# A change to a kernel

A Trainium2 kernel in raw Bass. Each change is traced through the code before it is run; then its result is given, and at the end why.

## The inputs

From the reference program:

~~~python
D_MODEL = 2048
BATCH = 1
SEQ = 256
DEPTH = 2
DEC_BATCH = 8
DEC_SEQ = 4
PAST_LEN = 2048
PAGE_SIZE = 128
PLE_DIM = 256
CONV_W = 4
CHUNK = 64
EPS = 1e-6
GDN_HEAD = 128
GDN_QK_HEADS = D_MODEL // GDN_HEAD
GDN_V_HEADS = 2 * GDN_QK_HEADS
GDN_REP = GDN_V_HEADS // GDN_QK_HEADS
GDN_QK_W = GDN_QK_HEADS * GDN_HEAD
GDN_V_W = GDN_V_HEADS * GDN_HEAD
GDN_CONV_DIM = 2 * GDN_QK_W + GDN_V_W
GDN_IN = GDN_CONV_DIM + GDN_V_W + 2 * GDN_V_HEADS
SSD_D_INNER = 2 * D_MODEL
SSD_HEAD = 64
SSD_HEADS = SSD_D_INNER // SSD_HEAD
SSD_STATE = 128
SSD_GROUPS = 8
SSD_HPG = SSD_HEADS // SSD_GROUPS
SSD_GN = SSD_GROUPS * SSD_STATE
SSD_CONV_DIM = SSD_D_INNER + 2 * SSD_GN
SSD_IN = SSD_D_INNER + SSD_CONV_DIM + SSD_HEADS
SSD_NORM_GROUP = SSD_D_INNER // SSD_GROUPS
N_GDN_LAYERS = (DEPTH + 1) // 2
N_SSD_LAYERS = DEPTH // 2
kernel_name = "gdn_mamba2_hybrid_decode_step"
~~~

The reference program's inputs, by name, type and shape:

~~~text
x_prompt: float32 [1, 256, 2048]
x_sample: float32 [8, 4, 2048]
state_gdn: float32 [1, 8, 32, 128, 128]
cache_gdn_conv: float32 [1, 8, 3, 8192]
state_ssd: float32 [1, 8, 64, 64, 128]
cache_ssd_conv: float32 [1, 8, 3, 6144]
p_prompt: float32 [2, 1, 256, 256]
p_sample: float32 [2, 8, 4, 256]
norm_w: float32 [2, 2048]
gdn_w_in: float32 [1, 2048, 12352]
gdn_conv_w: float32 [1, 4, 8192]
gdn_A_log: float32 [1, 32]
gdn_dt_bias: float32 [1, 32]
gdn_norm_w: float32 [1, 128]
gdn_w_out: float32 [1, 4096, 2048]
ssd_w_in: float32 [1, 2048, 10304]
ssd_conv_w: float32 [1, 4, 6144]
ssd_conv_b: float32 [1, 6144]
ssd_A_log: float32 [1, 64]
ssd_dt_bias: float32 [1, 64]
ssd_D: float32 [1, 64]
ssd_norm_w: float32 [1, 4096]
ssd_w_out: float32 [1, 4096, 2048]
ple_w_proj: float32 [2, 256, 2048]
ple_w_gate: float32 [2, 2048, 2048]
ple_norm_w: float32 [2, 2048]
final_norm_w: float32 [2048]
~~~

## The kernel

This version passes the check below. Parts that the changes do not touch are left out, as marked.

~~~python
from contextlib import ExitStack
import concourse.bass as bass
from concourse import mybir
F32 = mybir.dt.float32
F32R = mybir.dt.float32r
ALU = mybir.AluOpType
ACT = mybir.ActivationFunctionType
AXIS = mybir.AxisListType
P = 128
D_MODEL = 2048
KT = D_MODEL // P
SEQ = 256
DEC_B, DEC_T = 8, 4
NS = DEC_B * DEC_T
T = SEQ + NS
CH = 128
NC = SEQ // CH
CONV_W = 4
PRE = CONV_W - 1
# ... lines 20 to 23 left out
GV = 2 * GH
SG, SH = 8, 64
HPG = SH // SG
SX = HPG // 2
HD = 64
UP, UC, US = PRE, PRE + SEQ, PRE + SEQ + PRE * DEC_B
UW = US + NS
CW = PRE + PRE * DEC_B
PC_G = 4 * (PRE * DEC_B + CONV_W)
PC_S = 6 * (PRE * DEC_B + CONV_W + 1)
# ... lines 34 to 36 left out
T_GPRO = 0
T_GLOOP = T_GPRO + 6
# ... lines 39 to 51 left out
C_NORM, C_PLE, C_FINAL, C_GNORM = 0, 32, 64, 80
C_GDT, C_GA, C_SDT, C_SA = 81, 82, 83, 84
C_SND = 85
# ... lines 55 to 61 stand in the diff
K_BM = 10
K_ROW = 16
K_SEL = 32
K_I8 = 64
N_CST = 11
def bc(ap, axis, n):
    a = ap.unsqueeze(axis)
    shape = list(a.shape)
    shape[axis] = n
    return a.to_broadcast(shape)
# ... lines 72 to 85 left out
    def link(self, ins):
        self.n += 1
        ins.then_inc(self.sem, 1)
        self.eng.wait_ge(self.sem, self.m * self.per + (self.base + self.n))
def build(nc, weights, x_in, p_in, prm_in, cst_in, gpack, spack, gstate, sstate,
          y_out, gconv_out, sconv_out, gst_p, gst_s, sst_p, sst_s,
          g_rows, s_rows, h_spill, G_DVE, G_ACT, S_DVE, S_ACT):
    with ExitStack() as ctx:
        def sb(name, shape, dt=F32):
            return ctx.enter_context(nc.sbuf_tensor(name, shape, dt))
        def sem(name):
            return ctx.enter_context(nc.semaphore(name))
# ... lines 98 to 104 left out
        cst = sb("cst", [P, N_CST, P])
# ... lines 106 to 108 left out
        arena = sb("arena", [P, ARENA])
        psj = [ctx.enter_context(nc.psum_tensor(f"psj{i}", [P, 512], F32)) for i in range(2)]
        psA, psB, psC, psD, psE, psF = (
            ctx.enter_context(nc.psum_tensor(f"ps{c}", [P, 512], F32)) for c in "ABCDEF")
        def carve(sizes):
            out, at = {}, 0
# ... lines 115 to 131 left out
        gU = ga["U"].rearrange("p (i u) -> p i u", i=4)
        gCR = ga["CR"].rearrange("p (i t) -> p i t", i=4)
# ... lines 134 to 137 left out
        gpc = ga["pc"].rearrange("p (h c) -> p h c", h=2)
        gpc_cache = [gpc[:, n, 0:48].rearrange("p (i c) -> p i c", i=2) for n in range(2)]
        gpc_tap = [gpc[:, n, 48:56].rearrange("p (i c) -> p i c", i=2) for n in range(2)]
        gco = ga["co"].rearrange("p (i c) -> p i c", i=4)
# ... lines 142 to 166 left out
        HRG = arena[:, ARENA - 9 * T:ARENA].rearrange("p (k t) -> p k t", k=9)
        sa = carve([("U", 6 * UW), ("CV", 6 * T), ("R2", HPG * T), ("RP", SX * 224), ("pc", PC_S),
# ... lines 169 to 172 left out
        sU = sa["U"].rearrange("p (i u) -> p i u", i=6)
        sCV = sa["CV"].rearrange("p (i t) -> p i t", i=6)
        sR2 = sa["R2"].rearrange("p (h t) -> p h t", h=HPG)
        sRP = sa["RP"].rearrange("p (i c) -> p i c", i=SX)
        spc = sa["pc"].rearrange("p (i c) -> p i c", i=6)
        spc_norm, spc_D = sa["ND"][:, 0:SX], sa["ND"][:, SX:2 * SX]
        sco = sa["co"].rearrange("p (i c) -> p i c", i=6)
        scc = sa["cc"].rearrange("p (k c j) -> p k c j", k=3, c=NC)
# ... lines 181 to 183 left out
        sX = sa["X"].rearrange("p (c h d) -> p c h d", c=NC, h=HPG)
        sXD = sa["XD"].rearrange("p (h d) -> p h d", h=HPG)
        sCB = sa["CB"].rearrange("p (c t) -> p c t", c=NC)
# ... lines 187 to 195 left out
        sS1 = hf[:, 4096:4608]
# ... lines 197 to 208 left out
        half_done = sem("half_done")
        took_act = sem("took_act")
# ... lines 211 to 216 left out
        def S(name):
            if name not in sems:
                sems[name] = sem(name)
            return sems[name]
# ... lines 221 to 258 left out
        def _(pe):
# ... lines 260 to 312 left out
            def gdn_mix(m, e, more):
# ... lines 314 to 445 left out
                if e == 41:
# ... lines 447 to 449 left out
                    for j in range(2):
                        for c in range(NC):
                            at = j * SEQ + c * CH
# ... lines 453 to 471 left out
            for n in range(4):
                for c in range(NC):
                    src = HRG[0:GV, (7, 6, 4, 5)[n], c * CH:(c + 1) * CH]
                    at = (n * NC + c) * GV
                    mm = pe.transpose(psD[:, at:at + GV], src, ident[0:GV, 0:GV])
            for n in range(5):
                src = HRG[0:GV, (7, 6, 4, 8, 5)[n], SEQ:T]
# ... lines 479 to 522 left out
            def ple(tp, te, xp, xe, td, ta, hs, es, hq):
                for i in range(KT):
# ... lines 525 to 529 left out
                    for kt in range(PLE_K):
                        if i == 0:
                            pe.wait_ge(xl_ready, xp + kt + 1)
                        at = (2 * i + kt) % 8
# ... lines 534 to 545 left out
                col_sum(psB[:, 0:T], dSQ[:, (KT - 1) % 2, :], start=False, stop=True).then_inc(S("ess"), 1)
                def add_sum(i, k):
                    pe.wait_ge(S("hsq"), i * 2 + (hq + k - 1))
                    col_sum(psA[:, 0:T], dSQ[:, k, :], start=False, stop=False).then_inc(S("hss"), 1)
# ... lines 550 to 553 left out
                for k in range(2, 4):
                    pe.wait_ge(took_act, ta + k - 1)
# ... lines 556 to 558 left out
                    col_sum(psA[:, 0:T], dSQ[:, k % 2, :], start=(k == 2), stop=False).then_inc(S("hss"), 1)
                with pe.Fori(2, KT // 2) as i:
                    for k in range(2):
                        pe.wait_ge(took_act, i * 2 + (ta + k - 1))
# ... lines 563 to 565 left out
                for k in range(2):
                    pe.wait_ge(S("hsq"), hq + 15 + k)
                    col_sum(psA[:, 0:T], dSQ[:, k, :], start=False, stop=(k == 1)).then_inc(S("hss"), 1)
            out_proj(T_O1, X0["ob1"], TD_O1, 4)
            ple(T_P1, T_E1, X0["p1"], X0["e1"], TD_P1, TA_E1, 16, 0, 16)
            def ssd_mix(m, e):
                if e == 21:
                    pe.wait_ge(S("s_cv"), m + 1)
                    pe.wait_ge(S("s_yd"), m + 1)
                    for c in range(NC):
                        pe.transpose(psA[:, c * P:(c + 1) * P], sCV[:, 0, c * CH:(c + 1) * CH], ident)
                        bank = (psB, psC)[c]
                        for i in range(SX):
                            pe.transpose(bank[:, i * P:(i + 1) * P], sCV[:, 2 + i, c * CH:(c + 1) * CH], ident)
# ... lines 580 to 586 stand in the diff
                    for b in range(DEC_B):
                        g = b % 4
                        mm = pe.matmul(psE[NS * g:NS * g + NS, :], sCM[:, 1, b, :], sS[:, b, :, :],
                                       start=(b < 4), stop=(b >= 4))
                    mm.then_inc(S("s_ro"), 1)
                if e == 29:
                    pe.wait_ge(S("s_roc"), m + 1)
                    for r in range(2):
                        pe.transpose(psF[:, 256 + r * P:256 + (r + 1) * P], sCM[:, 0, 4 * r:4 * r + 4, :], ident)
                    for i in range(SX):
# ... lines 597 to 603 stand in the diff
                for c in range(NC):
                    if e == (31, 39)[c]:
                        pe.wait_ge(S("s_w"), m * 2 + c + 1)
                        for i in range(SX):
                            for j in range(2):
                                mm = pe.matmul((psB, psC)[c][HD * j:HD * j + HD, i * P:(i + 1) * P],
                                               sX[:, c, 2 * i + j, :], sDT[:, 2 * i + j, :], start=True, stop=True)
                        mm.then_inc(S("s_y"), 1)
                if e == 35:
                    pe.wait_ge(S("s_s1"), m + 1)
                    for i in range(SX):
                        mm = pe.matmul(psD[:, i * P:(i + 1) * P], sS1[:, i * P:(i + 1) * P],
                                       sCV[:, 1, CH:2 * CH], start=True, stop=True)
                    mm.then_inc(S("s_off"), 1)
                    pe.wait_ge(S("s_xd"), m * 2 + 2)
                    pe.matmul(psA[:, :], sBT[:, 1, :], sa["XD"], start=True, stop=True).then_inc(S("s_s"), 1)
# ... lines 620 to 640 left out
            for k in range(7):
# ... lines 642 to 644 left out
                if k == 4:
                    pe.wait_ge(S("s_hrows"), 1)
                    for n in range(3):
                        for c in range(NC):
                            src = HRG[0:SH, (4, 6, 5)[n], c * CH:(c + 1) * CH]
                            at = (n * NC + c) * SH
# ... lines 651 to 670 left out
        def _(act):
            ao = Order(act, act_order)
            def upper(m, per, hc):
# ... lines 674 to 676 left out
                act.activation(wh[:, hc % 4], ring[:, hc % 4], ACT.Copy).then_inc(wh_ready, 1)
# ... lines 678 to 682 left out
            def split_x(src, n, t0):
                if t0:
                    act.wait_ge(half_done, 2 * t0)
                for kt in range(n):
                    act.activation(xh[:, kt, :], src(kt), ACT.Copy).then_inc(xh_ready, 1)
            def normed_x(base, t0, t_next):
# ... lines 689 to 693 left out
                for kt in range(KT):
# ... lines 695 to 697 left out
                    act.activation(xh[:, kt, :], dTM[:, kt % 2, :], ACT.Copy).then_inc(xh_ready, 1)
            def softplus_rows(n, dtc, ac, tile_t, pre, took):
                tile_wait(0, 0, tile_t)
                act.activation(HRG[0:n, 0, :], psj[tile_t % 2][0:n, 0:T], ACT.Identity,
                               bias=prm[0:n, dtc:dtc + 1]).then_inc(took_act, 1)
                ahead(0, 0, tile_t + 2)
                act.wait_ge(took_act, took + 1)
                ao.link(act.activation(HRG[0:n, 1, :], HRG[0:n, 0, :], ACT.Abs))
                act.activation(small[0:n, 2:3], prm[0:n, ac:ac + 1], ACT.Exp)
                act.activation(HRG[0:n, 1, :], HRG[0:n, 1, :], ACT.Exp, scale=-1.0).then_inc(S(pre + "exp"), 1)
# ... lines 708 to 711 left out
                act.wait_ge(S(pre + "cum"), 1)
                act.activation(HRG[0:n, 8, :], HRG[0:n, 6, :], ACT.Exp)
                act.activation(HRG[0:n, 5, :], HRG[0:n, 1, :], ACT.Exp).then_inc(S(pre + "eg"), 1)
# ... lines 715 to 720 stand in the diff
                if kt >= 2:
                    act.wait_ge(S("hss"), kt - 1)
                act.activation(dSQ[:, kt % 2, :], h[:, kt, :], ACT.Square).then_inc(S("hsq"), 1)
            ahead(0, 0, 0)
            normed_x(0, 0, 1)
            act.dma_start(h_spill, h[:, :, :]).then_inc(S("spill"), 16)
# ... lines 727 to 732 stand in the diff
                act.dma_start(gpc[:, 1, :], gpack[m, 1]).then_inc(S("g_pv_in"), 16)
            def g_load_states(m):
                act.dma_start(hf[:, 0:2048], gstate[m]).then_inc(S("g_st_in"), 16)
            def g_decays(m):
                act.wait_ge(S("g_dtx"), m + 1)
                act.wait_ge(S("g_r_in"), m * 16 + 16)
                for c in range(NC):
                    for j in range(2):
                        act.activation(gDT[:, 2 * c + j, :], gR[:, j, 0, c * CH:(c + 1) * CH], ACT.Relu,
                                       bias=gcc[:, 1, c, j:j + 1], scale=-1.0)
                for j in range(2):
                    ins = act.activation(gDTS[:, j, :], gR[:, j, 0, SEQ:T], ACT.Relu, bias=gscc[:, 1, j:j + 1],
                                         scale=-1.0)
                ao.link(ins)
                act.activation(ga["DT"], ga["DT"], ACT.Exp, scale=-1.0).then_inc(S("g_dte"), 1)
            def g_load_qk(m):
                act.dma_start(gpc[:, 0, :], gpack[m, 0]).then_inc(S("g_pq_in"), 16)
            def g_qk_silu(m):
                act.wait_ge(S("g_convq"), m + 1)
                act.dma_start(gconv_out[m, 0], gco[:, 0:2, :]).then_inc(S("g_cq_out"), 16)
                act.activation(gCR[:, 0:2, :], gCR[:, 0:2, :], ACT.Silu).then_inc(S("g_qk"), 1)
                act.wait_ge(S("g_qk"), m + 1)
                act.activation(gSQ[:, :, :], gCR[:, 0:2, :], ACT.Square).then_inc(S("g_sq"), 1)
            def g_qk_sums(m):
                act.wait_ge(S("g_ss"), m + 1)
                act.activation(ga["OS"][:, 6:10], psB[:, 0:4], ACT.Copy, scale=float(P))
                act.activation(ga["OS"][0:NS, 10:12], psB[0:NS, 4:6], ACT.Copy, scale=float(P)) \
# ... lines 760 to 766 stand in the diff
            softplus_rows(GV, C_GDT, C_GA, 2, "g_", TA_G + 2)
            g_qk_silu(0)
            softplus_log(GV, "g_")
            tile_wait(0, 0, 3)
            act.activation(HRG[0:GV, 7, :], psj[1][0:GV, 0:T], ACT.Sigmoid).then_inc(took_act, 1)
# ... lines 772 to 774 left out
            act.activation(ga["OR"][:, 6:12], ga["OS"][:, 6:12], ACT.Sqrt, bias=eps_c, scale=1.0 / P) \
# ... lines 776 to 779 left out
                .then_inc(S("g_rows_out"), 16)
            take(4, 2)
# ... lines 782 to 788 stand in the diff
            act.activation(ccol[:, 0:256], psD[:, 0:256], ACT.Copy)
            act.activation(ga["sc"], psD[:, 256:256 + 5 * GV], ACT.Copy).then_inc(S("g_ccolc"), 1)
            g_decays(0)
            def gdn_body(m, full):
                per = 6 if full else 0
                zt = T_GLOOP + 2 if full else T_GEND
                def take_z(j):
                    tile_wait(m if full else 0, per, zt + j)
                    act.activation(gZS[:, j, :], psj[(zt + j) % 2][:, 0:T], ACT.Silu).then_inc(took_act, 1)
                def up(n):
                    upper(m if full else 0, 2 * per, 2 * (T_GLOOP if full else T_GEND) + n)
# ... lines 800 to 808 left out
                if full:
                    tile_wait(m, per, T_GLOOP)
                    take_u(0, gU)(psj[T_GLOOP % 2]).then_inc(took_act, 1)
# ... lines 812 to 821 left out
                if full:
                    tile_wait(m, per, T_GLOOP + 1)
                    take_u(1, gU)(psj[(T_GLOOP + 1) % 2]).then_inc(took_act, 1)
# ... lines 825 to 827 left out
                act.wait_ge(S("g_convv"), m + 1)
                act.dma_start(gconv_out[m, 1], gco[:, 2:4, :]).then_inc(S("g_cv_out"), 16)
                if full:
                    g_load_v(m + 1)
                act.activation(gCR[:, 2:4, :], gCR[:, 2:4, :], ACT.Silu).then_inc(S("g_cv"), 1)
# ... lines 833 to 835 left out
                for c in range(NC):
                    for j in range(2):
                        u = 2 * c + j
                        act.activation(gVB[:, u, :], psB[:, u * P:(u + 1) * P], ACT.Copy,
                                       scale=gcc[:, 0, c, j:j + 1])
                for j in range(2):
                    ins = act.activation(gVBS[:, j, :], psF[0:NS, j * P:(j + 1) * P], ACT.Copy,
                                         scale=gscc[0:NS, 0, j:j + 1])
# ... lines 844 to 848 left out
                def values(c):
# ... lines 850 to 852 left out
                    for j in range(2):
                        ins = act.activation(gVND[:, 2 * c + j, :], psC[:, j * P:(j + 1) * P], ACT.Copy,
                                             scale=gcc[:, 3, c, j:j + 1])
                    ins.then_inc(S("g_vnd"), 1)
                for j in range(2):
                    ins = act.activation(gOT[:, j, :], psD[NS:2 * NS, j * P:(j + 1) * P], ACT.Copy,
                                         scale=gscc[NS:2 * NS, 3, j:j + 1])
# ... lines 860 to 863 left out
                for j in range(2):
                    ins = act.activation(gVNDS[:, j * P:(j + 1) * P], psA[:, j * P:(j + 1) * P], ACT.Copy,
                                         scale=gscc[:, 4, j:j + 1])
# ... lines 867 to 870 left out
                act.activation(ga["S1"], psE[:, 0:2 * P], ACT.Copy).then_inc(S("g_s1"), 1)
# ... lines 872 to 888 left out
                act.activation(ga["OR"], ga["OS"], ACT.Sqrt, bias=eps_c, scale=1.0 / P).then_inc(S("g_rs2"), 1)
# ... lines 890 to 893 left out
                act.dma_start(gst_s[m], hf[:, 0:2048]).then_inc(S("g_st_out"), 16)
                up(12)
# ... lines 896 to 902 stand in the diff
                act.wait_ge(S("g_sp_out"), m * 16 + 16)
                act.wait_ge(S("g_cv_out"), m * 16 + 16)
                if full:
# ... lines 906 to 912 stand in the diff
                gdn_body(m, True)
            ao.leave(GH - 1)
            gdn_body(GH - 1, False)
            act.dma_start(h[:, :, :], h_spill).then_inc(S("h_back"), 16)
            def dense(t0, src):
                split_x(src, KT, t0)
# ... lines 919 to 923 left out
            def ple(tp, te, es, hq, hbase, td, end):
# ... lines 925 to 937 left out
                def gate(i, k):
                    act.wait_ge(half_done, i * 4 + 2 * (te + k) + 2)
                    act.wait_ge(S("hnew"), i * 2 + (hq - 16 + k - 1)) if hq - 16 + k - 1 > 0 else None
                    act.activation(dSG[:, k % 2, :], psj[(te + k) % 2][:, 0:T], ACT.Sigmoid).then_inc(took_act, 1)
# ... lines 942 to 977 left out
            def s_load_rows(m):
                act.dma_start(sa["R2"].rearrange("p (h t) -> p h t", h=HPG),
                              s_rows[m].rearrange("h c -> (h c)").partition_broadcast(P)
                              .rearrange("p (h c) -> p h c", h=HPG)[:, :, 0:T]).then_inc(S("s_r_in"), 16)
# ... lines 982 to 986 left out
            def s_load_pack(m):
                act.dma_start(sa["pc"], spack[m]).then_inc(S("s_pc_in"), 16)
# ... lines 989 to 1002 left out
            for k in range(1, 7):
                tile_wait(0, 0, T_SPRO + k)
                take_u(k - 1, sU)(psj[(T_SPRO + k) % 2]).then_inc(took_act, 1)
                ahead(0, 0, T_SPRO + k + 2)
                if k == 3:
# ... lines 1008 to 1011 left out
                    act.dma_start(sr[:, T + 160:T + 192], HRG[0:SH, 4, SEQ:T]).then_inc(S("s_rows_out"), 16)
# ... lines 1013 to 1018 left out
                if k == 5:
                    act.wait_ge(S("s_ccol"), 1)
                    act.activation(ccol[:, 0:384], psA[:, 0:384], ACT.Copy).then_inc(S("s_ccolc"), 1)
            def ssd_body(m, full):
# ... lines 1023 to 1026 left out
                def took(k):
                    tile_wait(mt, per, t0 + k)
                    bank = psj[(t0 + k) % 2]
                    if k in u_of:
                        take_u(u_of[k], sU)(bank).then_inc(took_act, 1)
                    if k in z_of:
                        act.activation(sZS[:, z_of[k], :], bank[:, 0:T], ACT.Silu).then_inc(took_act, 1)
# ... lines 1034 to 1036 left out
                def decays(c):
                    for hh in range(HPG):
                        ins = act.activation(sDT[:, hh, :], sR2[:, hh, c * CH:(c + 1) * CH], ACT.Relu,
                                             bias=scc[:, 1, c, hh:hh + 1], scale=-1.0)
                    ins.then_inc(S("s_dtx"), 1)
                    act.wait_ge(S("s_dtx"), m * 2 + c + 1)
                    act.activation(sa["DT"], sa["DT"], ACT.Exp, scale=-1.0).then_inc(S("s_dt"), 1)
# ... lines 1044 to 1055 stand in the diff
                act.activation(sEGc, sR2[:, :, SEQ - 1], ACT.Exp)
                act.activation(sEGb, sR2[:, :, T - DEC_B:T], ACT.Exp)
                act.wait_ge(S("s_decx"), m + 1)
                act.activation(sa["DEC"], sa["DEC"], ACT.Exp).then_inc(S("s_dec"), 1)
                decays(0)
                if full:
                    act.wait_ge(S("s_cv"), m + 1)
                    s_load_pack(m + 1)
                took(2)
                act.wait_ge(S("s_ro"), m + 1)
                act.activation(sRO, psE[:, :], ACT.Copy).then_inc(S("s_roc"), 1)
                act.wait_ge(S("s_s"), m * 2 + 1)
                act.activation(sS1, psA[:, :], ACT.Copy).then_inc(S("s_s1"), 1)
                took(3)
                act.wait_ge(S("s_y"), m * 2 + 1)
                decays(1)
                act.activation(sYT[:, :, 0:CH], psB[:, :].rearrange("p (i t) -> p i t", i=SX), ACT.Copy) \
                    .then_inc(S("s_y0"), 1)
                took(4)
                act.wait_ge(S("s_xt"), m + 1)
                act.activation(sXT, psE[:, :], ACT.Copy).then_inc(S("s_xtc"), 1)
                act.wait_ge(S("s_s2"), m + 1)
                act.dma_start(sst_p[m], sS1).then_inc(S("s_sp_out"), 16)
                act.dma_start(sconv_out[m], sa["co"]).then_inc(S("s_co_out"), 16)
                if full:
                    s_load_rows(m + 1)
                took(5)
                s_states_out(m, 0)
                took(6)
# ... lines 1085 to 1088 left out
                act.activation(sa["ZS"], sa["YT"], ACT.Square).then_inc(S("s_sq"), 1)
# ... lines 1090 to 1094 left out
                act.activation(sTMr, psE[:, 0:T], ACT.Sqrt, bias=eps_c, scale=1.0 / (SX * P)).then_inc(S("s_root"), 1)
# ... lines 1096 to 1100 left out
                    took(9)
                s_states_next(m, 2, full)
                s_states_next(m, 3, full)
# ... lines 1104 to 1110 stand in the diff
            ao.leave(SG - 1)
            ssd_body(SG - 1, False)
            act.dma_start(h[:, :, :], h_spill).then_inc(S("h_back"), 16)
# ... lines 1114 to 1118 left out
            act.activation(dRS, psA[:, 0:T], ACT.Sqrt, bias=eps_c, scale=1.0 / D_MODEL).then_inc(S("n_root"), 1)
# ... lines 1120 to 1124 left out
        def _(dve):
# ... lines 1126 to 1151 left out
            def gate_rows(n, pre):
# ... lines 1153 to 1155 left out
                dve.tensor_scalar(H[:, 4, :], H[:, 2, :], -1.0, None, ALU.add).then_inc(S(pre + "w1"), 1)
# ... lines 1157 to 1191 left out
            def conv_tap(U, CV, n, tap, cache, co, j):
                if j == 0:
                    do.link(dve.tensor_copy(U[:, :, UC:US], cache))
                    dve.tensor_copy(co[:, :, 0:PRE], U[:, :, UC - PRE:UC])
                    dve.tensor_copy(co[:, :, PRE:CW], U[:, :, UW - PRE * DEC_B:UW])
                for i in range(n):
                    for dst, a, w in (((0, SEQ), j, SEQ), ((SEQ, T), UC + DEC_B * j, NS)):
                        out, src = CV[:, i, dst[0]:dst[1]], U[:, i, a:a + w]
                        if j == 0:
                            ins = dve.tensor_scalar(out, src, tap(i, j), None, ALU.mult)
                        else:
                            ins = dve.scalar_tensor_tensor(out, src, tap(i, j), out, ALU.mult, ALU.add)
                return ins
            def conv(U, CV, n, tap, cache, co, ready):
                for j in range(CONV_W):
                    ins = conv_tap(U, CV, n, tap, cache, co, j)
                    if j < CONV_W - 1:
                        do.link(ins)
                ins.then_inc(ready, 1)
            def gdn_qk_conv(m, took):
                dve.wait_ge(S("g_pq_in"), m * 16 + 16)
                dve.wait_ge(took_act, took)
# ... lines 1214 to 1220 left out
            def take_out(t0, k):
                dve.wait_ge(half_done, 2 * (t0 + k) + 2)
                dve.tensor_copy(Y[:, k, :], psj[(t0 + k) % 2][:, 0:T]).then_inc(took_dve, 1)
# ... lines 1224 to 1240 left out
            def gdn_body(m, full):
                dve.wait_ge(S("g_tok"), m + 1)
                kk = bc(psC[:, 0:256].rearrange("p (c t) -> p c t", c=NC), 2, 2)
                qk = bc(psC[:, 256:512].rearrange("p (c t) -> p c t", c=NC), 2, 2)
                do.link(dve.tensor_tensor(u4(gAT[:, :, :]), u4(gAT[:, :, :]), kk, ALU.mult))
                do.link(dve.tensor_tensor(gP[:, :, :], gAT[:, :, :], bc(cst[:, K_M1, :], 1, 4), ALU.mult))
                dve.tensor_tensor(gDE[:, 1], bc(ident, 1, 4), gP[:, :, :], ALU.subtract) \
# ... lines 1248 to 1250 left out
                do.link(dve.tensor_tensor(gATS[:, :, :], gATS[:, :, :], bc(gTS, 1, 2), ALU.mult))
                dve.tensor_tensor(gQKS[:, :, :], gDTS[0:NS], bc(psE[0:NS, 0:NS], 1, 2), ALU.mult)
                dve.tensor_tensor(gNS[:, :, :], bc(ident[0:NS, 0:NS], 1, 2), gATS[:, :, :], ALU.subtract) \
                    .then_inc(S("g_as"), 1)
                dve.tensor_tensor(gQD[:, :, :], bc(gKN[:, 0, CH:2 * CH], 1, 2), gR[:, :, 2, CH:2 * CH], ALU.mult) \
                    .then_inc(S("g_rf"), 1)
                for n in range(2):
                    ins = dve.tensor_tensor((gMK, gMQ)[n].rearrange("p b (t c) -> p b t c", c=DEC_B),
# ... lines 1259 to 1271 stand in the diff
                                      half(bc(cst[:, K_LEV + lv, :], 1, 4), lv, 0), ALU.mult) \
                        .then_inc(S("g_pm"), 1)
                def less_q(lv):
                    if lv < 5:
                        dve.wait_ge(S("g_qd"), m * 5 + lv + 1)
                        D = half(gDE[:, 0], lv, 0)
                        dve.tensor_tensor(D, D, packed(psA[:, 0:2 * P], lv), ALU.subtract).then_inc(S("g_dd"), 1)
                    dve.wait_ge(S("g_qe"), m * 6 + lv + 1)
                    E = half(gDE[:, 1], lv, 1)
                    dve.scalar_tensor_tensor(E, packed(psE[:, 0:2 * P], lv), cst[:, K_BM, K_ROW + lv:K_ROW + lv + 1],
# ... lines 1282 to 1292 stand in the diff
                            .then_inc(S("g_bs"), 1)
                    if lv == 4:
                        dve.wait_ge(S("g_sample_pe"), m * 6 + SMP_PE["esp"])
                        dve.tensor_copy(gES[:, :, :, :],
                                        bc(psD[0:NS, 320:320 + 2 * NS].rearrange("p (j t) -> p j t", j=2), 2, 4)) \
                            .then_inc(S("g_es"), 1)
                    if lv == 4:
# ... lines 1300 to 1305 stand in the diff
                                       gpc_cache[0], gco[:, 0:2, :], j)
                        if j < CONV_W - 1:
# ... lines 1308 to 1310 left out
                if full:
                    dve.wait_ge(S("g_pq_in"), m * 16 + 32)
                    dve.wait_ge(took_act, m * 6 + 8)
# ... lines 1314 to 1317 left out
                for j in range(2):
                    ins = dve.scalar_tensor_tensor(gVBS[:, j, :], psD[0:NS, j * P:(j + 1) * P], gscc[0:NS, 2, j:j + 1],
# ... lines 1320 to 1343 left out
                def states(g):
                    bank = (psA, psB, psC, psD)[g]
                    for r in range(2):
                        b = 4 * r + g
                        for j in range(2):
                            at = r * 256 + j * P
# ... lines 1350 to 1354 left out
                dve.tensor_reduce(ga["OS"][:, 0:6], gSQO[:, :, :], AXIS.X, ALU.add).then_inc(S("g_oss"), 1)
# ... lines 1356 to 1392 left out
            dve.wait_ge(took_act, 4)
# ... lines 1394 to 1402 left out
            dve.wait_ge(took_act, 6)
            with dve.Fori(0, GH - 1) as m:
                do.enter(m, G_DVE)
                gdn_body(m, True)
                dve.wait_ge(took_act, m * 6 + 12)
            do.leave(GH - 1)
            gdn_body(GH - 1, False)
            def out_proj(t0, xb, td, back, first):
                with dve.Fori(first // 2, KT // 2) as i:
                    for k in range(2):
                        dve.wait_ge(half_done, i * 4 + 2 * (t0 + k) + 2)
                        dve.tensor_copy(Y[:, i * 2 + k, :], psj[(t0 + k) % 2][:, 0:T]).then_inc(took_dve, 1)
# ... lines 1415 to 1426 left out
            def ple(tp, te, xp, xe, td, layer, hq):
                lower_x(lambda kt: dp[:, kt, :], PLE_K, xp)
                for i in range(KT):
# ... lines 1430 to 1433 left out
                    dve.tensor_copy(eb[:, i, :], psj[(tp + i) % 2][:, 0:T]).then_inc(took_dve, 1)
# ... lines 1435 to 1442 left out
                with dve.Fori(0, KT // 2) as i:
                    do.enter(i, 2)
                    for k in range(2):
                        dve.wait_ge(took_act, i * 2 + ((TA_E1, TA_E2)[layer] + k + 1))
                        do.link(dve.tensor_tensor(dTM[:, k, :], eb[:, i * 2 + k, :], dSG[:, k, :], ALU.mult))
                        dve.tensor_tensor(h[:, i * 2 + k, :], h[:, i * 2 + k, :], dTM[:, k, :], ALU.add) \
# ... lines 1449 to 1454 left out
            do.link(dve.memset(sU[:, :, 0:PRE], 0.0))
            gate_rows(SH, "s_")
            dve.wait_ge(S("s_eg"), 1)
# ... lines 1458 to 1476 stand in the diff
                    ins = dve.tensor_tensor(
# ... lines 1478 to 1484 stand in the diff
                    n = DEC_T - s
                    ins = dve.tensor_tensor(sPR[:, OFF[s]:OFF[s] + LEN[s]].rearrange("p (t b) -> p t b", b=8),
                                            Ct[:, s:, :], bc(Bt[:, 8 * s:8 * s + 8], 1, n), ALU.mult)
                for n in range(2):
                    ins = dve.tensor_tensor(sCM[:, n].rearrange("p b (t c) -> p b t c", c=DEC_B),
# ... lines 1490 to 1505 stand in the diff
                dve.wait_ge(S("s_s"), m * 2 + 1)
                decayed(1)
                dve.tensor_tensor(sXS[:, :, :], sCV[:, 2:6, SEQ:T], sRP[:, :, 192:224], ALU.mult)
                dve.wait_ge(S("s_dec"), m + 1)
                dve.wait_ge(S("s_smp"), m + 1)
                ys = sYT[:, :, SEQ:T]
                y4 = lambda ap: ap.rearrange("p i (t b) -> p i t b", b=8)
                dve.tensor_copy(sa["BM"], psF[:, 256:512])
                do.link(dve.tensor_tensor(ys, sRP[:, :, 160:192],
                                          psF[:, P:2 * P].rearrange("p (i k) -> p i k", i=SX), ALU.mult))
                for s in range(DEC_T):
                    a = OFF[s] + LEN[s] - 8
                    ins = dve.tensor_tensor(sXE[:, :, :, 8 * s:8 * s + 8], bc(sXS[:, :, 8 * s:8 * s + 8], 2, 4),
                                            bc(sDEC[:, :, a:a + 8], 2, 4), ALU.mult)
# ... lines 1520 to 1534 left out
                dve.tensor_tensor(sDT[:, :, :], sDT[:, :, :], bc(sCB[:, 1, :], 1, HPG), ALU.mult).then_inc(S("s_w"), 1)
                dve.wait_ge(S("s_s"), m * 2 + 2)
                s1 = sS1.rearrange("p (h d) -> p h d", h=HPG)
                do.link(dve.tensor_tensor(s1, s1, bc(sEGc, 2, HD), ALU.mult))
                dve.tensor_tensor(sS1, sS1, psA[:, :], ALU.add).then_inc(S("s_s2"), 1)
# ... lines 1540 to 1550 left out
                for b in range(DEC_B):
# ... lines 1552 to 1558 left out
                    if b == 3 and not last:
                        dve.wait_ge(S("s_pc_in"), m * 16 + 32)
                        dve.wait_ge(S("s_co_out"), m * 16 + 16)
                        dve.wait_ge(took_act, took0 + 4)
# ... lines 1563 to 1576 left out
                else:
                    dve.wait_ge(took_act, took0 + 9)
                    ssd_conv(1)
            def gate_y(m):
                dve.wait_ge(took_act, took_z[0])
                dve.tensor_tensor(sa["YT"], sa["YT"], sa["ZS"], ALU.mult).then_inc(S("s_g"), 1)
            took_z = [0]
            dve.wait_ge(S("s_pc_in"), 16)
            for g in range(2):
                dve.wait_ge(took_act, TA_S + 1 + S_CONV[g][1])
# ... lines 1587 to 1605 left out
    for part in range(k):
# ... lines 1607 to 1617 left out
def kernel(**inputs):
# ... lines 1619 to 1670 left out
    cst = np.zeros((P, N_CST, P), np.float32)
    cst[:, K_ID], cst[:, K_ONE], cst[:, K_INC] = i == j, 1.0, j >= i
    cst[:, K_M1] = (i % 2 == 0) & (j == i + 1)
    for lv in range(6):
# ... lines 1675 to 1682 left out
    gpack, spack = [], []
# ... lines 1684 to 1688 left out
    for g in range(SG):
# ... lines 1690 to 1694 left out
        at = C_SND + 2 * SX * g
        prm[:, at:at + SX], prm[:, at + SX:at + 2 * SX] = chan(a["ssd_norm_w"], mine)[:, :, 0], chan(D, mine)[:, :, 0]
    gpack, spack = np.stack(gpack), np.stack(spack)
# ... lines 1698 to 1733 left out
~~~

## The check

Each version is built for the chip and then run in the instruction-level simulator with its race detector on. The run must end, and the outputs must be finite and agree with the reference within bounds. A version can fail by a data race, a semaphore race, a deadlock, NaN or inf, wrong values, a read of memory that it has not written, or a refusal by the build. The simulator fills memory that was never written with NaN and refuses most reads of bytes that still belong to an earlier tile.

## Change 1, to the kernel above

~~~diff
--- before.py
+++ after.py
@@ -55,7 +55,7 @@
 N_PRM = C_SND + 2 * SX * SG
 SMP_PE = {n: i + 1 for i, n in enumerate(("ast", "sqs", "esp", "smp", "us", "osm"))}
 SMP_ACT = {n: i + 1 for i, n in enumerate(("asc", "kmc", "qs", "vnds"))}
-G_DVE_LINKS, S_DVE_LINKS = 15, 35
+G_DVE_LINKS, S_DVE_LINKS = 17, 36
 S_CONV = ((0, 2), (2, 5), (5, 6))
 ARENA = 15900
 K_ID, K_ONE, K_INC, K_M1, K_LEV = 0, 1, 2, 3, 4
@@ -580,7 +580,7 @@
                         mm = pe.matmul(psD[:, c * CH:(c + 1) * CH], sCV[:, 0, c * CH:(c + 1) * CH],
                                        sCV[:, 1, c * CH:(c + 1) * CH], start=True, stop=True)
                     mm.then_inc(S("s_tok"), 1)
-                if e == 24:
+                if e == 27:
                     pe.wait_ge(S("s_pr"), m + 1)
                     col_sum(psF[:, 0:NPAIR], sPR)
                     pe.wait_ge(S("s_st_in"), m * 64 + 64)
@@ -597,7 +597,7 @@
                         mm = pe.matmul(psF[:, P + NS * i:P + NS * i + NS], sRO[:, i * P:(i + 1) * P], tok_sel,
                                        start=True, stop=True)
                     mm.then_inc(S("s_smp"), 1)
-                if e == 27:
+                if e == 25:
                     pe.wait_ge(S("s_xd"), m * 2 + 1)
                     pe.wait_ge(S("s_btc"), m + 1)
                     pe.matmul(psA[:, :], sBT[:, 0, :], sa["XD"], start=True, stop=True).then_inc(S("s_s"), 1)
@@ -715,6 +715,7 @@
             act.wait_ge(S("prm_in"), 16)
             act.wait_ge(S("konst"), 1)
             act.dma_start(gpc[:, 0, :], gpack[0, 0]).then_inc(S("g_pq_in"), 16)
+            act.dma_start(gpc[:, 1, :], gpack[0, 1]).then_inc(S("g_pv_in"), 16)
             for kt in range(KT):
                 if kt % 4 == 0:
                     act.wait_ge(S(f"x_in{kt // 4}"), 16)
@@ -727,6 +728,12 @@
             def take_u(i, U):
                 return lambda bank: (act.activation(U[:, i, UP:UC], bank[:, 0:SEQ], ACT.Copy),
                                      act.activation(U[:, i, US:UW], bank[:, SEQ:T], ACT.Copy))[1]
+            def take_v(m, i):
+                def taken(bank):
+                    act.wait_ge(S("g_pv_in"), m * 16 + 16)
+                    act.activation(gCR[:, i, :], bank[:, 0:T], ACT.Copy, scale=gpc_tap[1][:, i - 2, PRE:CONV_W])
+                    return take_u(i, gU)(bank)
+                return taken
             def g_load_rows(m):
                 act.dma_start(ga["R"], g_rows[m].partition_broadcast(P)).then_inc(S("g_r_in"), 16)
             def g_load_v(m):
@@ -760,7 +767,7 @@
                     .then_inc(S("g_nc"), 1)
             def take(k, i):
                 tile_wait(0, 0, k)
-                take_u(i, gU)(psj[k % 2]).then_inc(took_act, 1)
+                (take_u(i, gU) if i < 2 else take_v(0, i))(psj[k % 2]).then_inc(took_act, 1)
                 ahead(0, 0, k + 2)
             take(0, 0)
             take(1, 1)
@@ -782,7 +789,6 @@
             act.wait_ge(S("g_rows_out"), 16)
             act.wait_ge(S("spill"), 16)
             g_load_rows(0)
-            g_load_v(0)
             g_load_states(0)
             take(5, 3)
             act.wait_ge(S("g_ccol"), 1)
@@ -896,7 +902,7 @@
                 if full:
                     g_decays(m + 1)
                     tile_wait(m, per, T_GLOOP + 4)
-                    take_u(2, gU)(psj[T_GLOOP % 2]).then_inc(took_act, 1)
+                    take_v(m + 1, 2)(psj[T_GLOOP % 2]).then_inc(took_act, 1)
                 up(13)
                 act.wait_ge(S("g_y"), m + 2)
                 act.wait_ge(S("g_st_out"), m * 16 + 16)
@@ -906,7 +912,7 @@
                     g_load_states(m + 1)
                     up(14)
                     tile_wait(m, per, T_GLOOP + 5)
-                    take_u(3, gU)(psj[(T_GLOOP + 5) % 2]).then_inc(took_act, 1)
+                    take_v(m + 1, 3)(psj[(T_GLOOP + 5) % 2]).then_inc(took_act, 1)
                     up(15)
             with act.Fori(0, GH - 1) as m:
                 ao.enter(m, G_ACT)
@@ -1044,12 +1050,14 @@
                 def conv_silu(m, g):
                     act.wait_ge(S("s_conv"), m * 3 + g + 1)
                     for i in range(*S_CONV[g]):
-                        ins = act.activation(sCV[:, i, :], sCV[:, i, :], ACT.Silu, bias=spc[:, i, 28:29])
+                        ins = act.activation(sCV[:, i, 0:SEQ], sCV[:, i, 0:SEQ], ACT.Silu, bias=spc[:, i, 28:29])
                     return ins
                 took(0)
                 conv_silu(m, 1)
                 took(1)
                 conv_silu(m, 2).then_inc(S("s_cv"), 1)
+                act.wait_ge(S("s_sconv"), m + 1)
+                act.activation(sCV[:, :, SEQ:T], sCV[:, :, SEQ:T], ACT.Silu).then_inc(S("s_scv"), 1)
                 act.wait_ge(S("s_tok"), m + 1)
                 act.activation(sa["BT"], psA[:, 0:2 * P], ACT.Copy).then_inc(S("s_btc"), 1)
                 act.wait_ge(S("s_r_in"), m * 16 + 16)
@@ -1104,7 +1112,7 @@
                 act.wait_ge(S("s_yd"), m + 2)
             act.wait_ge(S("s_conv"), 1)
             for i in range(*S_CONV[0]):
-                act.activation(sCV[:, i, :], sCV[:, i, :], ACT.Silu, bias=spc[:, i, 28:29])
+                act.activation(sCV[:, i, 0:SEQ], sCV[:, i, 0:SEQ], ACT.Silu, bias=spc[:, i, 28:29])
             with act.Fori(0, SG - 1) as m:
                 ao.enter(m, S_ACT)
                 ssd_body(m, True)
@@ -1259,13 +1267,15 @@
                                             bc(gKN[:, 1 - n, SEQ:T].rearrange("p (t b) -> p t b", b=DEC_B), 1, DEC_B),
                                             bc(seq_mask, 2, DEC_T), ALU.mult)
                 ins.then_inc(S("g_mk"), 1)
-                def v_tap(j):
-                    ins = conv_tap(gU[:, 2:4, :], gCR[:, 2:4, :], 2, lambda i, j: gpc_tap[1][:, i, j:j + 1],
-                                   gpc_cache[1], gco[:, 2:4, :], j)
-                    if j < CONV_W - 1:
+                def v_tap(i, j):
+                    for a, b, at in ((0, SEQ, j), (SEQ, T, UC + DEC_B * j)):
+                        out = gCR[:, 2 + i, a:b]
+                        ins = dve.scalar_tensor_tensor(out, gU[:, 2 + i, at:at + b - a], gpc_tap[1][:, i, j:j + 1],
+                                                       out, ALU.mult, ALU.add)
+                    if (i, j) == (1, PRE - 1):
+                        ins.then_inc(S("g_convv"), 1)
+                    else:
                         do.link(ins)
-                    else:
-                        ins.then_inc(S("g_convv"), 1)
                 def mask_p(lv):
                     dve.wait_ge(S("g_p"), m * 6 + lv + 1)
                     dve.tensor_tensor(half(gP[:, :], lv, 0), packed(psC[:, 0:2 * P], lv),
@@ -1282,11 +1292,14 @@
                                              E, ALU.mult, ALU.add).then_inc(S("g_de"), 1)
                 dve.wait_ge(S("g_pv_in"), m * 16 + 16)
                 dve.wait_ge(S("g_e1"), m + 1)
+                do.link(dve.tensor_copy(gU[:, 2:4, UC:US], gpc_cache[1]))
+                dve.tensor_copy(gco[:, 2:4, 0:PRE], gU[:, 2:4, UC - PRE:UC])
+                dve.tensor_copy(gco[:, 2:4, PRE:CW], gU[:, 2:4, UW - PRE * DEC_B:UW])
                 for lv in range(6):
                     mask_p(lv)
-                    if lv < CONV_W:
-                        v_tap(lv)
-                    if lv == 2:
+                    if lv < PRE:
+                        v_tap(0, lv)
+                    if lv == 3:
                         dve.wait_ge(S("g_sample_pe"), m * 6 + SMP_PE["sqs"])
                         dve.tensor_tensor(gBS[:, :, :], bc(ident[0:NS, 0:NS], 1, 2),
                                           psD[0:NS, 256:256 + 2 * NS].rearrange("p (j t) -> p j t", j=2), ALU.add) \
@@ -1300,6 +1313,8 @@
                         if not full:
                             lower_x(lambda kt: Y[:, kt, :], KT, X0["oa1"])
                     less_q(lv)
+                    if lv < PRE:
+                        v_tap(1, lv)
                 def qk_taps(js):
                     for j in js:
                         ins = conv_tap(gU[:, 0:2, :], gCR[:, 0:2, :], 2, lambda i, j: gpc_tap[0][:, i, j:j + 1],
@@ -1458,19 +1473,43 @@
             dve.memset(small[:, 4:5], 0.0).then_inc(S("s_hrows"), 1)
             dve.memset(small[:, 5:6], 0.0).then_inc(S("s_yd"), 1)
             def ssd_conv(g):
-                a, b = S_CONV[g]
-                conv(sU[:, a:b], sCV[:, a:b], b - a, lambda i, j: spc[:, a + i, 24 + j:25 + j], spc[:, a:b, 0:24],
-                     sco[:, a:b], S("s_conv"))
+                for j in range(CONV_W):
+                    for i in range(*S_CONV[g]):
+                        out, src, w = sCV[:, i, 0:SEQ], sU[:, i, j:j + SEQ], spc[:, i, 24 + j:25 + j]
+                        if j == 0:
+                            ins = dve.tensor_scalar(out, src, w, None, ALU.mult)
+                        else:
+                            ins = dve.scalar_tensor_tensor(out, src, w, out, ALU.mult, ALU.add)
+                    if j < CONV_W - 1:
+                        do.link(ins)
+                ins.then_inc(S("s_conv"), 1)
+            def ssd_conv_sample():
+                do.link(dve.tensor_copy(sU[:, :, UC:US], spc[:, :, 0:24]))
+                out = sCV[:, :, SEQ:T]
+                part = [out] + [sa[n][:, a:a + 6 * NS].rearrange("p (i t) -> p i t", i=6)
+                                for n, a in (("XE", 0), ("XE", 6 * NS), ("BM", 0))]
+                for j in range(CONV_W):
+                    at = UC + DEC_B * j
+                    ins = dve.tensor_tensor(part[j], sU[:, :, at:at + NS],
+                                            spc[:, :, 24 + j:25 + j].to_broadcast([P, 6, NS]), ALU.mult)
+                do.link(ins)
+                dve.tensor_tensor(out, out, part[1], ALU.add)
+                dve.tensor_copy(sco[:, :, 0:PRE], sU[:, :, UC - PRE:UC])
+                dve.tensor_copy(sco[:, :, PRE:CW], sU[:, :, UW - PRE * DEC_B:UW])
+                do.link(dve.tensor_tensor(part[2], part[2], part[3], ALU.add))
+                do.link(dve.tensor_tensor(out, out, part[2], ALU.add))
+                dve.tensor_tensor(out, out, spc[:, :, 28:29].to_broadcast([P, 6, NS]), ALU.add) \
+                    .then_inc(S("s_sconv"), 1)
             def ssd_body(m, took0, last=False):
                 dve.wait_ge(S("s_yd"), m + 1)
                 dve.wait_ge(S("s_pc_in"), m * 16 + 16)
                 dve.wait_ge(took_act, took0)
                 dve.wait_ge(S("s_r_in"), m * 16 + 16)
                 dve.wait_ge(S("s_rp_in"), m * 32 + 32)
+                ssd_conv(2)
                 dve.tensor_copy(scc.rearrange("p k c j -> p (k c) j"),
                                 ccol[:, 0:6 * SH].rearrange("p (k h) -> p k h", h=SH)[:, :, bass.ds(m * HPG, HPG)])
                 dve.tensor_copy(sa["ND"], prm[:, C_SND:N_PRM][:, bass.ds(m * 2 * SX, 2 * SX)])
-                ssd_conv(2)
                 A = sRP[:, :, 0:NS].rearrange("p i (t b) -> p i t b", b=8)
                 for s in range(DEC_T):
                     n = DEC_T - s
@@ -1478,7 +1517,18 @@
                         sDEC[:, :, OFF[s]:OFF[s] + LEN[s]].rearrange("p i (t b) -> p i t b", b=8),
                         A[:, :, s:, :], bc(sRP[:, :, 8 * s:8 * s + 8], 2, n), ALU.subtract)
                 ins.then_inc(S("s_decx"), 1)
-                dve.wait_ge(S("s_cv"), m + 1)
+                ssd_conv_sample()
+                dve.wait_ge(S("s_tok"), m + 1)
+                def decayed(c):
+                    dve.tensor_tensor(sXD, sX[:, c], bc(scc[:, 2, c, :], 2, HD), ALU.mult).then_inc(S("s_xd"), 1)
+                for c in range(NC):
+                    ins = dve.tensor_tensor(sX[:, c], (psB, psC)[c][:, :].rearrange("p (h d) -> p h d", h=HPG),
+                                            bc(scc[:, 0, c, :], 2, HD), ALU.mult)
+                do.link(ins)
+                decayed(0)
+                dve.tensor_tensor(sCB[:, :, :], psD[:, 0:2 * P].rearrange("p (c t) -> p c t", c=NC),
+                                  bc(cst[:, K_INC, :], 1, NC), ALU.mult).then_inc(S("s_cb"), 1)
+                dve.wait_ge(S("s_scv"), m + 1)
                 Bt = sCV[:, 0, SEQ:T]
                 Ct = sCV[:, 1, SEQ:T].rearrange("p (t b) -> p t b", b=8)
                 for s in range(DEC_T):
@@ -1490,16 +1540,6 @@
                                             bc((Bt.rearrange("p (t b) -> p t b", b=8), Ct)[n], 1, DEC_B),
                                             bc(seq_mask, 2, DEC_T), ALU.mult)
                 ins.then_inc(S("s_pr"), 1)
-                dve.wait_ge(S("s_tok"), m + 1)
-                def decayed(c):
-                    dve.tensor_tensor(sXD, sX[:, c], bc(scc[:, 2, c, :], 2, HD), ALU.mult).then_inc(S("s_xd"), 1)
-                for c in range(NC):
-                    ins = dve.tensor_tensor(sX[:, c], (psB, psC)[c][:, :].rearrange("p (h d) -> p h d", h=HPG),
-                                            bc(scc[:, 0, c, :], 2, HD), ALU.mult)
-                do.link(ins)
-                decayed(0)
-                dve.tensor_tensor(sCB[:, :, :], psD[:, 0:2 * P].rearrange("p (c t) -> p c t", c=NC),
-                                  bc(cst[:, K_INC, :], 1, NC), ALU.mult).then_inc(S("s_cb"), 1)
                 dve.wait_ge(S("s_cb"), m + 1)
                 dve.wait_ge(S("s_dt"), m * 2 + 1)
                 dve.tensor_tensor(sDT[:, :, :], sDT[:, :, :], bc(sCB[:, 0, :], 1, HPG), ALU.mult).then_inc(S("s_w"), 1)
~~~

### Trace

1. The hunks in order:
- Link constants: 15 to 17 (GDN) and 35 to 36 (SSD).
- PE: the `s_pr` block (psF, psE) moves from e 24 to 27. The `s_s` block (psA) moves from e 27 to 25.
- ACT prologue: the `gpc[:, 1]` load moves early and `g_load_v(0)` goes.
- New `take_v` writes `gCR[:, i]` and then `gU`. It is used for channels 2 and 3, in the prologue and in the loop.
- ACT SSD: prompt Silu is limited to 0:SEQ, and one sample Silu sits between `s_sconv` and `s_scv`.
- DVE GDN: `v_tap(i, j)` has three taps, the cache and `gco` copies come first, and `gBS` moves from lv 2 to lv 3.
- DVE SSD: the conv is prompt only, `ssd_conv_sample` uses XE and BM, and the sX/XD/CB work moves ahead of the pair products.

2. Do the link counts agree? The old GDN v path had one link inside `conv_tap` at j=0 and one after each of j=0,1,2, so 4. The new path has one after the cache copy and six taps less the last, so 6. 15+2=17. The old SSD had three groups of 1+3, so 12. The new one has three groups of 3, which is 9, plus sample links after the copy, the four products, part[2] and `out`, which is 4; together 13. 35+1=36. Both agree.

3. Is `take_v` the right tap? `PRE:CONV_W` is 3:4, a [P,1] scale. Tap 3 reads gU at 3..259 = UP..UC for prompt tokens and at UC+24=283=US for samples, exactly `bank[:, 0:T]`. Taps 0,1,2 are added after. For j=0 the sample source is 259..291 and for j=2 it is 275..307, inside UW=315. The copy into UC:US is linked before them. The arithmetic holds. ACT may read PSUM and take an SBUF pointer scale.

4. Does the scale exist when read? The prologue waits `g_pv_in` 16 and the early DMA gives 16. In trip m the wait is (m+1)*16+16. `g_load_v(m + 1)` was issued earlier on ACT after `g_convv` m+1, so for m=0 the count is 32 and for m=14 it is 256. The next overwrite of `gpc[:, 1]` follows `g_convv` m+2, whose DVE taps follow the took_act increments of `take_v`. Ordered in both directions.

5. Do DVE taps see ACT's `gCR` write? The increment is on the last activation of `take_u`. The Trainium skill's TensorE page calls ACT a strict FIFO. Before the loop DVE waits `took_act` 6, and at the end of trip m it waits m*6+12, covering both v tiles. Each RMW of one `gCR` row is separated by `do.link`: v_tap(0,0), v_tap(1,0), v_tap(0,1) and so on. The last, (1,2), carries `g_convv`, on which ACT's Silu and the `gco` DMA wait. The `gco` copies precede it in DVE order.

6. May ACT overwrite `gCR[:, 2:4]` at the end of trip m? Its readers after the DVE taps are ACT's Silu and PE's value transposes. ACT copies psB and psF into gVB and gVBS in the same trip, long before `take_v(m + 1, 2)`. `gco` reuse is guarded by ACT's `g_cv_out` m*16+16 wait before `take_v(m + 1, 3)`. The carve list and possible aliases of CR and of the second half of pc during the prologue are left out. The first half of each is already used there.

7. Can the later `gBS` block PE? DVE now needs `g_p` for level 3 before `g_bs`. If PE waited on `g_bs` before making that product there would be a cycle. The PE lines are left out. The only printed bound is that DVE wants "esp" at lv 4, after level 3. No cycle is shown. `g_convv` comes after less_q(2) instead of after mask_p(3), so it is no later, and ACT's wait is safe.

8. SSD conv split, is any product lost? Prompt taps use sU[i, j:j+256] and Silu with bias. For samples, four products land in `out`, XE 0:192, XE 192:384 and BM 0:192. XE is written elsewhere as 4x4x32=512 columns and BM receives 256, so both fit. The fourth product is linked. `out += part[1]` is followed by a linked `part[2] += part[3]`, whose completion on the in-order engine also covers the first sum. Then `out += part[2]` is linked, and the bias is added. Sum and bias are complete, and ACT's Silu without bias is right.

9. Who still uses XE and BM of trip m-1? XE feeds PE's XT product, which ACT copies. BM feeds state work consumed by DVE's b loop in the same trip. The next trip's sample conv comes after that loop and after `s_yd` m+1. No open reader appears, though part of the PE code is left out.

10. Is `spc` overwritten under the sample conv? `s_load_pack(m + 1)` follows ACT's `s_sconv` m+1 wait, and that increment sits on the last `spc` reader. Closed. `sco` is written before `s_sconv`. Its DMA follows `s_s2`, and DVE waits `s_co_out` m*16+16 at b == 3 before the next trip.

11. Does ACT overwrite sU while the sample conv reads it? Rows 0 to 4 are now read inside body m, after ACT may have done `took(0)` and `took(1)`, both before the `s_sconv` wait. If either were a U tile, a race would follow. `u_of` is left out. DVE waits `took0 + 4` before group 0 and `took0 + 9` before group 1, which fits U rows 0,1 at tiles 2,3, with Z tiles first. `took(2)` is after the `s_sconv` wait. This is consistent with safety but not proven.

12. SSD order and deadlock. ACT: Silu group 2, wait `s_sconv`, then `s_tok`. DVE reaches `s_sconv` needing neither `s_cv` nor `s_tok`. PE at 21 needs `s_cv` and `s_yd`, both given. DVE gives `s_xd` (PE 25), then `s_cb`, then waits `s_scv`, already served, and gives `s_pr` (PE 27). ACT then waits `s_ro` and `s_s`. PE 29 needs `s_roc`. ACT's `took(2)` precedes `s_ro`. No cycle appears.

13. Moved reads. `scc` is written before `s_decx`, on which ACT waits before `decays(0)`. For DVE's own sX product, the sample conv's four links intervene. psA at e 25 is guarded by `s_btc`. `decayed(1)` still follows the wait on `s_s` m*2+1. DVE dropped its `s_cv` wait, but the pair products that stood behind it read only sample columns, guarded by `s_scv`. ACT's prompt Silu and DVE's sample writes are disjoint columns.

14. Weighing: no fault is found in the printed lines. The riskiest new access is the late read of sU rows in `ssd_conv_sample`, closed against tile 2 onward by `act.wait_ge(S("s_sconv"), m + 1)` and for tiles 0 and 1 only by inference. Next come the later `g_bs` and prologue aliasing. The forecast is a pass, with a data race as the main alternative.

Verdict before the run: it passes the check (chance of passing: 75 in 100).

### Result

The version passed the check. It also gave the right result on a Trainium2 chip.

## Why change 1 passed

A near version failed with a data race:

~~~text
RaceCondition: Single-core race (core 0)
WRITE(arena) without proper synchronization with prior op READ(arena) which is DVE instruction #1971, but this WRITE is only synchronized with DVE instructions through #1970.
Prior Instruction I-8027 : DVE TensorCopy out=[dt.float32@arena_set+6992:[[15900, 128], [27, 6], [1, 3]]] in=[dt.float32@arena_set+256:[[15900, 128], [315, 6], [1, 3]]] 
Current Instruction I-6233 : ACT Activation wait:S[half_done]>=R[Activation_tmp_6230] out=[dt.float32@arena_set+3:[[15900, 128], [1, 256]]] in=[dt.float32@psj1_set:[[512, 128], [1, 256]], 0, 1, 0] func=ActivationFunctionType.Copy 
~~~

From that version to this one:

~~~diff
--- before.py
+++ after.py
@@ -1071,8 +1071,8 @@
                     s_load_pack(m + 1)
                 took(2)
+                act.wait_ge(S("s_ro"), m + 1)
+                act.activation(sRO, psE[:, :], ACT.Copy).then_inc(S("s_roc"), 1)
                 act.wait_ge(S("s_s"), m * 2 + 1)
                 act.activation(sS1, psA[:, :], ACT.Copy).then_inc(S("s_s1"), 1)
-                act.wait_ge(S("s_ro"), m + 1)
-                act.activation(sRO, psE[:, :], ACT.Copy).then_inc(S("s_roc"), 1)
                 took(3)
                 act.wait_ge(S("s_y"), m * 2 + 1)
@@ -1085,5 +1085,4 @@
                 act.wait_ge(S("s_s2"), m + 1)
                 act.dma_start(sst_p[m], sS1).then_inc(S("s_sp_out"), 16)
-                act.wait_ge(S("s_co"), m + 1)
                 act.dma_start(sconv_out[m], sa["co"]).then_inc(S("s_co_out"), 16)
                 if full:
@@ -1496,10 +1495,10 @@
                 do.link(ins)
                 dve.tensor_tensor(out, out, part[1], ALU.add)
+                dve.tensor_copy(sco[:, :, 0:PRE], sU[:, :, UC - PRE:UC])
+                dve.tensor_copy(sco[:, :, PRE:CW], sU[:, :, UW - PRE * DEC_B:UW])
                 do.link(dve.tensor_tensor(part[2], part[2], part[3], ALU.add))
                 do.link(dve.tensor_tensor(out, out, part[2], ALU.add))
                 dve.tensor_tensor(out, out, spc[:, :, 28:29].to_broadcast([P, 6, NS]), ALU.add) \
                     .then_inc(S("s_sconv"), 1)
-                dve.tensor_copy(sco[:, :, 0:PRE], sU[:, :, UC - PRE:UC])
-                dve.tensor_copy(sco[:, :, PRE:CW], sU[:, :, UW - PRE * DEC_B:UW]).then_inc(S("s_co"), 1)
             def ssd_body(m, took0, last=False):
                 dve.wait_ge(S("s_yd"), m + 1)
~~~

The sample conv now reads all six `sU` rows in one place, while ACT refills `sU` for the next trip. The tightest reader is the copy `sco[:, :, 0:PRE]` from `sU[:, :, UC - PRE:UC]`, columns 256 to 258. ACT's `take_u(0, sU)` writes columns 3 to 258 of row 0.

The passing version issues both `sco` copies before the bias add that carries `s_sconv`. ACT runs `act.wait_ge(S("s_sconv"), m + 1)` before `took(2)`, so the refill is ordered after the copies.

In the near version the copies came after that add. The message shows it: the read is DVE #1971, and the ACT write is ordered only through #1970, which is the bias add. The near version's `s_co` increment was awaited only before the `sconv_out` DMA, later than the write.

The ACT write is very likely `took(2)`. Anything after the `s_s` wait would already be ordered through `s_xd`, which DVE issues after the copies.

The deciding rule comes from the message and code: a wait covers DVE only through the instruction that increments. Swapping the `s_ro` and `s_s` waits does not bear on this pair, since both stand after `took(2)`. On the chip the passing version gave the right result; the near version was not run there.

The trace in hindsight. The forecast was right. Steps 10 and 11 decided it: the last `spc` reader carries `s_sconv`, "`sco` is written before `s_sconv`", and ACT waits there before `took(2)`. Step 11 rested on the left-out `u_of`; the near message supports it, since the row 0 write comes after the `s_sconv` wait and, by the code, before the `s_s` wait. It asked about conv reads in general and did not single out the cache copies. The pass settles for the checker the doubts left by hidden lines: aliasing of CR and pc in the prologue (6), the later `g_bs` (7), and leftover readers of XE and BM (9). The recounted links, 17 and 36, hold.

To carry over. When work that reads a buffer is moved next to a semaphore that releases the buffer for refilling, check that every reader, small cache copies included, is issued before the instruction that increments it.
